# A change to a kernel

A Trainium2 kernel in raw Bass. Each change is traced through the code before it is run; then its result is given, and at the end why.

## The inputs

From the reference program:

~~~python
D_MODEL = 1024
BATCH = 1
SEQ = 128
DEPTH = 2
DEC_BATCH = 1
DEC_SEQ = 256
PAST_LEN = 128
GRID_W = 64
HEAD_DIM = 64
ROPE_BASE = 10000.0
QBLOCK = 128
A_HEADS = 8
A_KV_HEADS = 2
WINDOW = 128
B_HEADS = 8
B_DK = 64
B_DV = 64
RET_CHUNK = 128
C_HEADS = 16
NB_ROWS = 8
NB_COLS = 16
D_FF = 2816
N_EXPERTS = 8
TOP_K = 2
D_FF_EXPERT = 2816
N_EVEN = (DEPTH + 1) // 2
N_ODD = DEPTH // 2
EPS = 1e-6
NEG = -1e30
A_Q = A_HEADS * HEAD_DIM
A_KV = A_KV_HEADS * HEAD_DIM
B_QK = B_HEADS * B_DK
B_V = B_HEADS * B_DV
IN_EVEN = A_Q + 2 * A_KV + 2 * B_QK + 2 * B_V
MIX_EVEN = A_Q + B_V
C_W = C_HEADS * HEAD_DIM
kernel_name = 'hybrid_diffusion_prefix_step'
_drawn_inputs = setup_inputs
def setup_inputs(seed: int = 0) -> dict:
    key = jax.random.key(seed)
    ks = jax.random.split(key, 32)
    def nrm(i, shape, scale):
        return jax.random.normal(ks[i], shape, jnp.float32) * scale
    D = D_MODEL
    base = jnp.asarray(np.log(2.0 ** (5 + np.arange(B_HEADS)) - 1.0), jnp.float32)
    return {
        'x_prompt': nrm(0, (BATCH, SEQ, D), 1.0),
        'x_sample': nrm(1, (DEC_BATCH, DEC_SEQ, D), 1.0),
        'cache_a_k': nrm(2, (DEC_BATCH, N_EVEN, PAST_LEN, A_KV_HEADS, HEAD_DIM), 1.0),
        'cache_a_v': nrm(3, (DEC_BATCH, N_EVEN, PAST_LEN, A_KV_HEADS, HEAD_DIM), 1.0),
        'state_ret_fwd': nrm(4, (DEC_BATCH, N_EVEN, B_HEADS, B_DK, B_DV), 1.0),
        'state_ret_bwd': nrm(5, (DEC_BATCH, N_EVEN, B_HEADS, B_DK, B_DV), 1.0),
        'cache_c_k': nrm(6, (DEC_BATCH, N_ODD, PAST_LEN, C_HEADS, HEAD_DIM), 1.0),
        'cache_c_v': nrm(7, (DEC_BATCH, N_ODD, PAST_LEN, C_HEADS, HEAD_DIM), 1.0),
        'c': nrm(8, (DEC_BATCH, D), 1.0),
        'c_ctx': nrm(9, (D,), 1.0),
        'mod_w': nrm(10, (DEPTH, D, 6 * D), D ** -0.5),
        'mod_b': nrm(11, (DEPTH, 6 * D), 0.02),
        'norm1_g': 1.0 + nrm(12, (DEPTH, D), 0.02),
        'norm2_g': 1.0 + nrm(13, (DEPTH, D), 0.02),
        'final_g': 1.0 + nrm(14, (D,), 0.02),
        'ev_w_in': nrm(15, (N_EVEN, D, IN_EVEN), D ** -0.5),
        'ev_w_out': nrm(16, (N_EVEN, MIX_EVEN, D), MIX_EVEN ** -0.5),
        'ev_sink': nrm(17, (N_EVEN, A_HEADS), 0.5),
        'ev_ret_logit_fwd': base + nrm(18, (N_EVEN, B_HEADS), 0.1),
        'ev_ret_logit_bwd': base + nrm(19, (N_EVEN, B_HEADS), 0.1),
        'ev_ffn_w_gu': nrm(20, (N_EVEN, D, 2 * D_FF), D ** -0.5),
        'ev_ffn_w_down': nrm(21, (N_EVEN, D_FF, D), D_FF ** -0.5),
        'od_w_qkv': nrm(22, (N_ODD, D, 3 * C_W), D ** -0.5),
        'od_w_out': nrm(23, (N_ODD, C_W, D), C_W ** -0.5),
        'od_rpb': nrm(24, (N_ODD, C_HEADS, 2 * NB_ROWS - 1, 2 * NB_COLS - 1), 0.1),
        'od_w_router': nrm(25, (N_ODD, D, N_EXPERTS), D ** -0.5),
        'od_moe_w_gu': nrm(26, (N_ODD, N_EXPERTS, D, 2 * D_FF_EXPERT), D ** -0.5),
        'od_moe_w_down': nrm(27, (N_ODD, N_EXPERTS, D_FF_EXPERT, D), D_FF_EXPERT ** -0.5),
    }
def setup_inputs(seed=0):
    import zlib
    import numpy as np
    out = dict(_drawn_inputs(seed))
    spreads = {}
    factors = {'final_g': 7.888, 'ev_sink': 8.0, 'od_rpb': 3.055}
    for name, (base, spread) in spreads.items():
        noise = np.random.default_rng([zlib.crc32(name.encode()), seed]).standard_normal(out[name].shape)
        drawn = base * np.exp(spread * noise) if base else spread * noise
        out[name] = jnp.asarray(drawn.astype(out[name].dtype))
    for name, factor in factors.items():
        out[name] = (out[name] * factor).astype(out[name].dtype)
    return out
~~~

## The kernel

This version passes the check below. Parts that the changes do not touch are left out, as marked.

~~~python
from contextlib import ExitStack
import numpy as np
import concourse.bass as bass
from concourse import mybir
F32 = mybir.dt.float32
F32R = mybir.dt.float32r
I32 = mybir.dt.int32
U32 = mybir.dt.uint32
ALU = mybir.AluOpType
ACT = mybir.ActivationFunctionType
AX = mybir.AxisListType.X
P = 128
D = 1024
KD = D // P
T = 3
DH = 64
GRID_W = 64
# ... lines 18 to 20 left out
C_W = C_HEADS * DH
# ... lines 22 to 25 left out
FF = 2816
E = 8
# ... lines 28 to 32 left out
BLK = 1024
SB = 4
FS = 512
NS = -(-FF // FS)
FF_PH = []
for _s in range(NS):
    for _g in range(2):
        _n = min(FS, FF - _s * FS)
        _j = FF_PH[-1][2] + FF_PH[-1][3] if FF_PH else 0
        FF_PH.append((_s, _g, _j, KD * _n // BLK, _s * FS, _n))
GB = FF_PH[-1][2] + FF_PH[-1][3]
# ... lines 44 to 46 left out
OV = 32
CAP = P + OV
XT = 2
FAR = 1 << 20
# ... lines 51 to 66 left out
assert EB % RM == 0 and T * P - CAP <= XT * P
assert IN_EVEN % 512 == 256 and EB % RAW == 0 and EB % HL == 0 and (MOD_STEP * SB) % RAW == 0
PADW = 127
# ... lines 70 to 76 stand in the diff
    _at += _n
NCONST = _at
def constants():
    c = np.zeros((P, NCONST), np.float32)
    def put(name, a):
        o, n = CONSTS[name]
        c[:, o:o + n] = np.asarray(a, np.float64).reshape(P, n)
    i = np.arange(P)
    put("ident", np.eye(P))
    put("ones", np.ones((P, P)))
# ... lines 87 to 92 stand in the diff
        for r in rows:
            sel[:, r, m] = 1
    put("sel", sel.reshape(P, 4 * P))
    nf = DH // 4
    inv = 10000.0 ** (-np.arange(nf, dtype=np.float32) / np.float32(nf))
    t = np.arange(2 * P)
    ang = np.stack([(t // GRID_W)[:, None] * inv, (t % GRID_W)[:, None] * inv], 1).astype(np.float32)
    cos, sin = np.cos(ang), np.sin(ang)
    put("ropec", np.concatenate([cos, cos], -1).reshape(2, P, DH).transpose(1, 0, 2))
    put("ropes", np.concatenate([-sin, sin], -1).reshape(2, P, DH).transpose(1, 0, 2))
    m0 = np.zeros((P, 2, 3 * P))
    m0[:, 0, 2 * P:] = np.where(i[None, :] + P - i[:, None] <= P, 0, NEG)
# ... lines 105 to 111 left out
    put("decay_at", np.tile(np.concatenate([i + 1, P - i]), (P, 1)))
    put("kcol", np.stack([P - 1 - i, i], 1))
    cq = i % GRID_W
    ck = np.arange(GRID_W)
    start = np.clip(cq - NB_COLS // 2, 0, GRID_W - NB_COLS)
    ok = (ck[None] >= start[:, None]) & (ck[None] < start[:, None] + NB_COLS)
    put("cmask", np.where(ok, 0, NEG))
    return c
def build(nc, a, outs):
    (x_prompt, x_sample, cache_a_k, cache_a_v, st_f, st_b, cache_c_k, cache_c_v, c_in, c_ctx, mod_w, mod_b,
     norm1_g, norm2_g, final_g, w_in, w_out0, sink, lg_f, lg_b, w_gu, w_down, w_qkv, w_out1, rpb, w_router,
     moe_gu, moe_down, const) = a
# ... lines 124 to 129 stand in the diff
            return ctx.enter_context(nc.semaphore(name))
        top = [0]
        def sb(name, shape, dt=F32, at=None):
            n = 4 * int(np.prod(shape[1:]))
            n = (n + 31) // 32 * 32
            o = top[0] if at is None else at
            h = nc.alloc_sbuf_tensor_at(name, shape, dt, offset=o)
            if at is None:
                top[0] = o + n
            return h
# ... lines 140 to 158 left out
        orow = sb("orow", [P, 2, T], U32)
# ... lines 160 to 171 left out
        oF = sb("oF", [P, DB, OV])
        oT = sb("oT", [P, KD, OV])
        eg = sb("eg", [P, FS])
        og = sb("og", [P, P])
        y_hi_t = sb("y_hi_t", [P, D], F32R)
        y_lo_t = sb("y_lo_t", [P, D], F32R)
        yo = sb("yo", [P, 2 * P])
# ... lines 179 to 184 stand in the diff
        top[0] = act_at + 12 * 1024
        wr = sb("wr", [P, KD, E])
        wr_hi = sb("wr_hi", [P, KD, E], F32R)
        wr_lo = sb("wr_lo", [P, KD, E], F32R)
        logits = sb("logits", [P, T, E])
        best = sb("best", [P, T, 8])
        best_i = sb("best_i", [P, T, 8], U32)
# ... lines 192 to 224 left out
        more = sb("more", [P, NCONST - CONSTS["ropec"][0]])
# ... lines 226 to 259 left out
        cm = sb("cm", [P, GRID_W])
        assert max(ff_top, top0, top[0], moe_top) <= nc.sbuf_usable_end, (ff_top, top0, top[0], nc.sbuf_usable_end)
        ps = ctx.enter_context(nc.psum_tensor("ps", [P, 8, 512], F32))
        def cst(name):
            o, n = CONSTS[name]
            base = CONSTS["ropec"][0]
            return keep[:, o:o + n] if o < base else more[:, o - base:o - base + n]
        ident = cst("ident")
        cs_by_k = cs4[:, 0:4 * KD].rearrange("p (k c) -> p k c", c=4)
        w_loaded = [sem(f"w_loaded{i}") for i in range(RAW)]
        hi_done = sem("hi_done")
        lo_done = sem("lo_done")
# ... lines 272 to 278 stand in the diff
        mg_v = sem("mg_v")
# ... lines 280 to 295 left out
        h_rows = sem("h_rows")
# ... lines 297 to 318 left out
        at_zs = sem("at_zs")
# ... lines 320 to 326 stand in the diff
        kdup_v = sem("kdup_v")
# ... lines 328 to 340 left out
        mix_done = sem("mix_done")
# ... lines 342 to 348 stand in the diff
        c1_in = sem("c1_in")
# ... lines 350 to 359 left out
        e_gu = sem("e_gu")
# ... lines 361 to 366 stand in the diff
        yo_out = sem("yo_out")
# ... lines 368 to 371 left out
        x_ga = sem("x_ga")
# ... lines 373 to 396 left out
        oh_v = sem("oh_v")
# ... lines 398 to 400 left out
        oht_ps = sem("oht_ps")
        oht_ev = sem("oht_ev")
# ... lines 403 to 481 left out
        TURN[GB + 3] = NS - 1
        def turned_at(b, nt):
            return [(TURN[b], t) for t in range(min(nt, 2)) if b in TURN] + \
                   [(TURN[b - 1], 2) for _ in range(nt - 2) if b - 1 in TURN]
# ... lines 486 to 494 stand in the diff
        block = ctx.enter_context(nc.Block())
        @block.sync
        def _(sp):
            def load(b, src):
                sp.wait_ge(lo_done, b + 1)
                view = rawb[:, slot_r(b), :]
                if len(src.shape) == 3:
                    view = view.rearrange("p (k n) -> p k n", n=src.shape[2])
                sp.dma_start(view, src).then_inc(w_loaded[slot_r(b)], 16)
# ... lines 504 to 506 left out
            def load_chunks(ch, w):
                for bs, o, n in ch:
                    rows = BLK // n
# ... lines 510 to 513 left out
            def load_ff(b0, gu, down):
                guv = kn(gu)
                for s, g, j, k, o, n in FF_PH:
                    rows = BLK // n
# ... lines 518 to 522 left out
            with sp.Fori(0, MOD_CH // MOD_STEP) as it:
                for c in range(MOD_STEP):
                    for i in range(SB):
# ... lines 526 to 528 left out
                        sp.dma_start(rawb[:, j % RAW, :].rearrange("p (k n) -> p k n", n=512),
                                     mw[:, 2 * i:2 * i + 2, bass.ds(col, 512)]).then_inc(w_loaded[j % RAW], 16)
# ... lines 531 to 540 left out
            with sp.Fori(0, E) as e:
                gu = kn(moe_gu[0, bass.ds(e, 1)].rearrange("e d n -> (e d) n"))
                down = moe_down[0, bass.ds(e, 1)].rearrange("e d n -> (e d) n")
                for s, g, j0, nb, o, n in FF_PH:
                    rows = BLK // n
# ... lines 546 to 550 left out
                for j in range(DB):
                    sp.wait_ge(m_free, e * EB + (GB + j + 1))
                    sp.dma_start(moe_raw(GB + j), down[j * P:(j + 1) * P, :]).then_inc(m_ld[(GB + j) % RM], 16)
        @block.gpsimd
        def _(pool):
            pool.dma_start(crow[0:8, :], c_ctx.rearrange("(k p) -> k p", p=P)).then_inc(crow_in, 16)
            pool.dma_start(crow[8:16, :], c_in[0].rearrange("(k p) -> k p", p=P)).then_inc(crow_in, 16)
            nkeep = CONSTS["ropec"][0]
            pool.dma_start(keep[:, :], const[:, 0:nkeep]).then_inc(keep_in, 16)
# ... lines 560 to 562 left out
            o1 = CONSTS["ones"][0]
            pool.wait_ge(mr_z, 1)
# ... lines 565 to 571 stand in the diff
            for d, src in enumerate((lg_f, lg_b)):
                pool.dma_start(lg[:, 1 + d, :], src[0].partition_broadcast(P)).then_inc(lg_in, 16)
                for u in range(2):
                    pool.dma_start(lg[DH * u:DH * (u + 1), 0, 4 * d:4 * d + 4],
                                   src[0].rearrange("(i u) -> u i", u=2)[u].partition_broadcast(DH),
                                   allow_slow_non_contiguous=True).then_inc(lg_in, 16)
# ... lines 578 to 584 stand in the diff
            pool.dma_start(padded.rearrange("(h r) c -> h r c", r=DR)[:, :, 48:48 + 2 * NB_COLS - 1],
                           rpb[0][:, NB_ROWS - 4:NB_ROWS + 3, :]).then_inc(pad_in, 16)
            def norm_rows(n):
# ... lines 588 to 592 left out
                for q in range(3):
                    c0 = lay * 6 * D + (3 * half + q) * D
                    pool.dma_start(mrow[32 * q + 4:32 * q + 5, :], mod_b[lay:lay + 1, c0 - lay * 6 * D:c0 - lay * 6 * D + D])\
# ... lines 596 to 603 left out
            def norm_mods(n):
                for q in range(3):
                    c0 = (n // 2) * 6 * D + (3 * (n % 2) + q) * D
                    pool.dma_start(mrow[32 * q:32 * q + 4, :], mods[:, c0:c0 + D]).then_inc(m_in, 16)
# ... lines 608 to 630 left out
            pool.wait_ge(x_upd, 12)
# ... lines 632 to 642 stand in the diff
                for qt in range(2):
                    for rq in range(2):
                        for u in range(2):
                            row = (2 * i + u) * DR + 3 - (2 * qt + rq)
                            src = bass.AP(padded.tensor, row * PADW, [[1, GRID_W], [PADW, 4], [1, GRID_W]])
                            pool.dma_start(bmr[GRID_W * rq:GRID_W * (rq + 1), i % 2, 2 * qt + u, :, :], src)\
                                .then_inc(bm_in[i % 2], 16)
            bias_load(0)
            for i in range(8):
# ... lines 652 to 656 left out
                v = bm[:, i % 2, :, :, P:].rearrange("p a b (k c) -> p (a b) k c", c=GRID_W)
                m = cm[:, :].unsqueeze(1).unsqueeze(1).to_broadcast([P, 4, 4, GRID_W])
                nc.gpsimd.tensor_tensor(v, bmr[:, i % 2, :, :, ::-1], m, ALU.add).then_inc(bm_ok, 1)
# ... lines 660 to 662 left out
            pool.wait_ge(stored, 16 * 8)
# ... lines 664 to 673 stand in the diff
                                   yo[g * OV:(g + 1) * OV, :]).then_inc(yo_out, 16)
            pool.wait_ge(yo_out, 64 * E)
            pool.wait_ge(routed, 2)
            for c in range(2):
                for t in range(T):
                    pool.indirect_dma_start(oy[:, c, t, :], None, over,
                                            bass.IndirectOffsetOnAxis(ap=orow[:, c, t:t + 1], axis=0),
                                            bounds_check=E * OV - 1, oob_is_err=False).then_inc(oy_in, 16)
            for t in range(T):
                pool.wait_ge(h_rows, 13 + t)
# ... lines 684 to 687 left out
        def _(pe):
# ... lines 689 to 720 left out
            def norm(n, turn):
                norm_bc(n)
                turn_in(turn, lambda t, k: h[:, t, k * P:(k + 1) * P], lambda t: pe.wait_ge(h_rows, T * n + t + 1))
# ... lines 724 to 738 left out
            def dense(ch, base, gates=None, before_last=None):
                for c, (bs, o, n) in enumerate(ch):
# ... lines 741 to 744 left out
                    rows = BLK // n
                    for i, b in enumerate(bs):
                        pe.wait_ge(lo_done, b + 1 + RAW)
                        for kk in range(rows):
                            k = i * rows + kk
                            for t in range(T):
# ... lines 751 to 753 left out
                                mm = mm3(ps[:, idx % 6, 0:n], hT_hi[:, k, t * P:(t + 1) * P],
                                         hT_lo[:, k, t * P:(t + 1) * P], wblk(whi, b, n)[:, kk, :],
                                         wblk(wlo, b, n)[:, kk, :], k == 0, k == KD - 1)
# ... lines 757 to 759 left out
            def prep(lay, i):
                p0, proj = (4, proj1) if lay else (0, proj0)
# ... lines 762 to 768 stand in the diff
                        pe.wait_ge(at_kT, ki)
                    for c in range(4):
                        if lay == 0:
                            src = kdup[:, c, P * ki:P * (ki + 1)]
                        else:
                            src = (ck1[:, P * i:P * (i + 1)], proj[:, 1, C_W + P * i:C_W + P * (i + 1)],
                                   proj[:, 2, C_W + P * i:C_W + P * (i + 1)],
                                   proj[:, 0, C_W + P * i:C_W + P * (i + 1)])[c]
                        mm = nc.tensor.transpose(ps[:, kb, c * P:(c + 1) * P], src, ident)
# ... lines 778 to 909 left out
            def feed(nt, b0):
# ... lines 911 to 923 left out
                for s, g, j, nb, o, n in FF_PH:
                    rows = BLK // n
# ... lines 926 to 938 left out
                for j in range(DB):
                    begin(GB + j)
                    w_hi, w_lo = (wblk(w, b0 + GB + j, 512) for w in (whi, wlo))
                    for t in range(nt):
                        if j == 0:
                            pe.wait_ge(sg_a, T * NS)
                            if t:
                                pe.wait_ge(gu_v, T * (NS - 1) + 2 * t - 1)
                        if j % 4 == 0:
                            pe.wait_ge(ft_lo, T * (j // 4) + t + 1)
                        for half in range(2):
                            mm = mm3(ps[:, 2 * t + half, :], fT_hi[:, j, t * P:(t + 1) * P],
# ... lines 951 to 968 stand in the diff
                yc = slice(512 * half, 512 * (half + 1))
                nc.tensor.matmul(o, ohT[:, m * P:(m + 1) * P], y_hi_t[:, yc], start=True, stop=False)
                return nc.tensor.matmul(o, ohT[:, m * P:(m + 1) * P], y_lo_t[:, yc], start=False, stop=True)
            def scatter_last(e, i, within=True):
                if i == 0:
                    pe.wait_ge(y_lo, e + 1)
                if i == 4 and within:
                    pe.wait_ge(e_flo, e * NS + 1)
                if isinstance(e, int) or i > 1:
                    pe.wait_ge(sc_v, e * 6 + max(i - 1, 0))
# ... lines 979 to 985 stand in the diff
                pe.wait_ge(ga_lo, e * 2 + 2)
                def turn(s):
                    pe.wait_ge(e_gu, e * NS + (s + 1))
                    if s < 2:
                        pe.wait_ge(sc_v, e * 6 + 3 * (s + 1))
                    else:
                        pe.wait_ge(e_flo, e * NS + (s - 1))
                    for c in range(WIDTH[s] // P):
                        mm = nc.tensor.transpose(ps[:, 6 + s % 2, c * P:(c + 1) * P], eg[:, c * P:(c + 1) * P], ident)
                    if more:
                        if s:
                            pe.wait_ge(e_fhi, e * NS + s)
                        mm = nc.tensor.transpose(ps[:, 3, P:2 * P], og[:, :], ident)
                    mm.then_inc(e_ft, 1)
                def begin(b):
# ... lines 1001 to 1013 stand in the diff
                    pe.wait_ge(lo_done, e * EB + (B_MOE + b + 1 + RAW))
                for s, g, j0, nb, o, n in FF_PH:
                    rows = BLK // n
                    for i in range(nb):
                        b = j0 + i
                        begin(b)
                        for kk in range(rows):
                            k = i * rows + kk
                            if k == 0 and s:
                                pe.wait_ge(e_gu if g else e_sg, e * NS + s)
                            mm = mm3(ps[:, g, 0:n], eT_hi[:, k, :], eT_lo[:, k, :], moe_cols(whi, b, n)[:, kk, :],
                                     moe_cols(wlo, b, n)[:, kk, :], k == 0, k == KD - 1,
                                     None if more or kk else m_free)
                        mm.then_inc(pe_used, 1)
                    if more:
# ... lines 1029 to 1031 left out
                        if g and s:
                            pe.wait_ge(e_fhi, e * NS + s)
# ... lines 1034 to 1040 left out
                for j in range(DB):
                    b = GB + j
                    begin(b)
                    if j == 0:
                        pe.wait_ge(e_sg, e * NS + NS)
                    if j % 4 == 0:
                        pe.wait_ge(e_flo, e * NS + (j // 4 + 1))
                    w_hi, w_lo = (moe_cols(w, b, 512) for w in (whi, wlo))
                    for half in range(2):
                        mm = mm3(ps[:, 4 + half, :], eF_hi[:, j, :], eF_lo[:, j, :], w_hi[:, half, :], w_lo[:, half, :],
                                 j == 0, j == DB - 1, None if more or half else m_free)
                    mm.then_inc(pe_used, 1)
                    if more and (j % 4 == 3 or j == DB - 1):
                        for jj in range(j // 4 * 4, j + 1):
                            for q in range(4):
                                mm = nc.tensor.matmul(ps[q * OV:(q + 1) * OV, 2, 0:2 * P], oF[:, jj, :],
                                                      moe_raw(GB + jj)[:, q * 2 * P:(q + 1) * 2 * P], start=(jj == 0),
                                                      stop=(jj == DB - 1))
                        mm.then_inc(m_free, j % 4 + 1)
            def extra(e, p):
                def at(n, v):
                    return e * (XT * n) + p * n + v
# ... lines 1063 to 1069 stand in the diff
                pe.wait_ge(x_glo, at(2, 2))
                pe.wait_ge(x_otv, at(1, 1))
                for s, g, j0, nb, o, n in FF_PH:
                    rows = BLK // n
                    for i in range(nb):
                        b = j0 + i
                        pe.wait_ge(x_lo, at(EB, b + 1 + RAW))
                        for kk in range(rows):
                            k = i * rows + kk
# ... lines 1079 to 1082 left out
                    if g:
                        pe.wait_ge(x_gu, at(NS, s + 1))
# ... lines 1085 to 1087 left out
                        pe.wait_ge(x_flo, at(NS, s + 1))
# ... lines 1089 to 1103 left out
            nc.tensor.transpose(ps[:, 6, 0:16], crow[:, :], ident[0:16, 0:16]).then_inc(cc_t, 1)
            pe.wait_ge(cs_lo, 1)
            with pe.Fori(0, MOD_CH // MOD_STEP) as it:
                for c in range(MOD_STEP):
                    for i in range(SB):
# ... lines 1109 to 1112 left out
                        for kk in range(2):
# ... lines 1114 to 1116 left out
                            mm = nc.tensor.matmul(ps[:, c, :], cs4[:, 4 * k:4 * k + P], wblk(wlo, j, 512)[:, kk, :],
                                                  start=False, stop=(k == KD - 1))
# ... lines 1119 to 1123 left out
            dense(IN_CH, 0, 1)
# ... lines 1125 to 1131 stand in the diff
                    proj0[:, t, O_QR + P * (k - 4):O_QR + P * (k - 3)], lambda t: pe.wait_ge(mix_done, t + 1))
# ... lines 1133 to 1145 left out
            for t in range(T):
                for k in range(KD):
                    mm = mm3(ps[:, t, 0:E], hT_hi[:, k, t * P:(t + 1) * P], hT_lo[:, k, t * P:(t + 1) * P],
                             wr_hi[:, k, :], wr_lo[:, k, :], k == 0, k == KD - 1)
# ... lines 1150 to 1152 left out
            for t in range(T):
                for m in range(t + 1):
                    mm = nc.tensor.matmul(ps[:, 3 + t, 0:E], cst("before") if m == t else cst("ones"), msk[:, m, :],
                                          start=(m == 0), stop=(m == t))
            for m in range(T):
                mm = nc.tensor.matmul(ps[:, 6, 0:E], cst("ones"), msk[:, m, :], start=(m == 0), stop=(m == T - 1))
# ... lines 1159 to 1164 stand in the diff
                n_tok = pe.value_load(counts[0:1, bass.ds(e, 1)], min_val=0, max_val=T * P)
# ... lines 1166 to 1173 left out
            with pe.If(most < CAP + 1):
                pe.nop()
# ... lines 1176 to 1188 left out
        def _(act):
# ... lines 1190 to 1348 left out
            def expert(e):
# ... lines 1350 to 1358 left out
                for b in range(EB):
                    conv(e * EB + b + HL)
                    if b in TURN:
                        s, n = TURN[b], WIDTH[TURN[b]]
                        act.wait_ge(e_ft, e * NS + s + 1)
# ... lines 1364 to 1376 left out
                    if b == OH_TURN:
                        act.wait_ge(oht_ps, e + 1)
                        nc.scalar.activation(ohT[:, :], ps[:, 6, 0:T * P], ACT.Copy).then_inc(oht_ev, 1)
# ... lines 1380 to 1382 left out
            def extra(e, p):
# ... lines 1384 to 1399 left out
                for half in range(2):
                    act.wait_ge(x_ga, at(2, half + 1))
# ... lines 1402 to 1411 left out
                for s, g, j0, nb, o, n in FF_PH:
# ... lines 1413 to 1417 left out
                    else:
                        act.wait_ge(x_ft, at(NS, s + 1))
# ... lines 1420 to 1502 left out
        def _(dve):
# ... lines 1504 to 1511 left out
            def norm_rows(n):
                dve.wait_ge(nsq, T * (n + 1))
                nc.vector.tensor_scalar(st[:, 3:6], st[:, 0:3], 1.0 / D, EPS, ALU.mult, ALU.add).then_inc(nms, 1)
# ... lines 1515 to 1518 left out
                for t in range(T):
# ... lines 1520 to 1525 left out
                    if n == 4:
                        ins.then_inc(h_rows, 1)
                        continue
                    chain(ins)
                    nc.vector.tensor_tensor(h[:, t, :], h[:, t, :], ps[:, 4 * kind + 2:4 * kind + 4, :]
                                            .rearrange("p a n -> p (a n)"), ALU.add).then_inc(h_rows, 1)
# ... lines 1532 to 1556 left out
            def add_to_x(t, cols, src):
                chain(nc.vector.tensor_tensor(tmp_w[:, t, cols], src, gate[:, min(t, 1), cols], ALU.mult))
# ... lines 1559 to 1566 stand in the diff
                if c == 1:
                    dve.wait_ge(tb_a, 1)
                    chain(nc.vector.tensor_tensor(logd[:, :, :], logd[:, :, :], lgt[:, :, :], ALU.subtract))
                    for d in range(2):
                        ins = nc.vector.tensor_scalar(kdec[:, d, :], logd[:, 1 + d, :], cst("kcol")[:, d:d + 1], None,
# ... lines 1572 to 1577 left out
                if c == 4:
# ... lines 1579 to 1581 left out
                    for z, (d, t) in enumerate(((0, 0), (0, 1), (1, 0), (1, 2))):
                        nc.vector.tensor_tensor(kd[:, z, :].rearrange("p (n d) -> p n d", d=DH),
                                                proj0[:, t, O_KR:O_VR].rearrange("p (n d) -> p n d", d=DH),
# ... lines 1585 to 1591 stand in the diff
                    return cst(name).unsqueeze(1).to_broadcast([P, h1 - h0, P])
                chain(nc.vector.tensor_tensor(dm[:, h0:h1, :], dm[:, h0:h1, :], over_heads("is_ahead"), ALU.mult))
                chain(nc.vector.tensor_tensor(dm2[:, h0:h1, :], dm2[:, h0:h1, :], over_heads("is_behind"), ALU.mult))
                chain(nc.vector.tensor_tensor(dm[:, h0:h1, :], dm[:, h0:h1, :], dm2[:, h0:h1, :], ALU.add))
            def rotary(t):
# ... lines 1597 to 1599 left out
                cos = cst("ropec").rearrange("p (t d) -> p t d", t=2)[:, t - 1].unsqueeze(1).to_broadcast([P, nh, DH])
# ... lines 1601 to 1603 left out
                s4 = cst("ropes").rearrange("p (t a b) -> p t a b", t=2, a=4)[:, t - 1]
                for q in range(2):
                    sn = s4[:, q::2, :].unsqueeze(1).to_broadcast([P, nh, 2, DH // 4])
                    chain(nc.vector.tensor_tensor(r4[:, :, q::2, :], v4[:, :, 1 - q::2, :], sn, ALU.mult))
# ... lines 1608 to 1614 stand in the diff
                                          s3.unsqueeze(2).to_broadcast([P, 2, 2, DH])).then_inc(kdup_v, 1)
            def attention(lay):
                npair, u0, m0 = (4, 0, 0) if lay == 0 else (8, 24, 12)
                proj = proj0 if lay == 0 else proj1
                def scaled(n):
# ... lines 1620 to 1628 left out
                    else:
# ... lines 1630 to 1633 left out
                        nc.vector.scalar_tensor_tensor(out=s_sc[:, g % 2, :], in0=ps[:, g % 2, 0:w], scalar=SCALE,
                                                       in1=mask, op0=ALU.mult, op1=ALU.add).then_inc(at_sc, 1)
# ... lines 1636 to 1643 left out
                    if lay == 0 and u == 1:
                        dve.wait_ge(at_m, g + 1)
                        nc.vector.tensor_tensor(a_es[:, m % 3, :], a_neg[:, m % 3, :], sinks[:, 0, 2 * i:2 * i + 2],
                                                ALU.add).then_inc(at_zs, 1)
# ... lines 1648 to 1661 left out
                for n in range(N + 3):
# ... lines 1663 to 1667 left out
                        group_norm(n)
# ... lines 1669 to 1675 stand in the diff
                                              .to_broadcast([P, 8, DH]), ALU.mult))
                dve.wait_ge(u_ps, 4)
                for d, z in ((0, 1), (1, 3)):
                    nc.vector.tensor_tensor(SS[:, d, :, :], SS[:, d, :, :],
                                            ps[:, 4 + z, 0:4 * DH].rearrange("p (a b) -> p a b", b=DH), ALU.add).then_inc(ss_v, 1)
# ... lines 1681 to 1707 left out
            def group_norm(n):
# ... lines 1709 to 1712 left out
                elif n < 2 * T:
                    dve.wait_ge(gn_q, n - T + 1)
                    nc.vector.tensor_reduce(gst[:, 1, n - T, :], heads(gn2[:, n - T, :]), AX, ALU.add).then_inc(gn_q, 1)
# ... lines 1716 to 1749 left out
            def one_hot(e):
# ... lines 1751 to 1756 stand in the diff
                nc.vector.tensor_tensor(eT_lo[sl], ps[:, 6 + half, :].rearrange("p (k n) -> p k n", n=P),
                                        eT_hi[sl].bitcast(F32), ALU.subtract).then_inc(ga_lo, 1)
            def scattered(e, i):
# ... lines 1760 to 1762 left out
                nc.vector.scalar_tensor_tensor(out=acc[:, m, cols], in0=ps[:, 6 + half, :], scalar=comb[:, m, e:e + 1],
                                               in1=acc[:, m, cols], op0=ALU.mult, op1=ALU.add).then_inc(sc_v, 1)
# ... lines 1765 to 1768 left out
            def expert(e):
# ... lines 1770 to 1773 left out
                for b in range(EB):
                    conv(e * EB + b + HL)
                    if b in TURN:
                        s, n = TURN[b], WIDTH[TURN[b]]
                        dve.wait_ge(e_fhi, e * NS + s + 1)
                        nc.vector.tensor_tensor(eF_lo[:, 4 * s:4 * s + n // P, :],
                                                ps[:, 6 + s % 2, 0:n].rearrange("p (c m) -> p c m", m=P),
                                                eF_hi[:, 4 * s:4 * s + n // P, :].bitcast(F32), ALU.subtract).then_inc(e_flo, 1)
                    if b in U_END:
                        s, n = U_END[b], WIDTH[U_END[b]]
                        dve.wait_ge(pe_used, B_MOE + e * EB + b + HL)
                        dve.wait_ge(e_sg, e * NS + s + 1)
# ... lines 1786 to 1789 left out
                        split_y(e)
# ... lines 1791 to 1798 stand in the diff
            def extra(e, p):
# ... lines 1800 to 1802 left out
                for m in range(T):
                    ins = nc.vector.tensor_scalar(oh[:, m, 0:P], cst("slots")[:, 0:P], xpos[:, m:m + 1], None, ALU.is_equal)
                ins.then_inc(x_oh, 1)
                dve.wait_ge(x_oh, at(1, 1))
                nc.vector.tensor_scalar(xpos[:, :], xpos[:, :], -1.0 * P, None, ALU.add).then_inc(x_xp, 1)
# ... lines 1808 to 1816 left out
                for s, g, j0, nb, o, n in FF_PH:
                    for b in range(j0, j0 + nb):
                        conv(b)
                    if g:
                        dve.wait_ge(x_pe, at(EB, j0 + nb + HL))
                        dve.wait_ge(x_sg, at(NS, s + 1))
                        nc.vector.tensor_tensor(eg[:, 0:n], eg[:, 0:n], ps[:, 1, 0:n], ALU.mult).then_inc(x_gu, 1)
                        dve.wait_ge(x_fhi, at(NS, s + 1))
# ... lines 1825 to 1832 left out
                for i in range(6):
# ... lines 1834 to 1836 left out
                    nc.vector.scalar_tensor_tensor(out=acc[:, m, cols], in0=ps[:, 6 + half, :],
                                                   scalar=comb[:, m, bass.ds(e + 1, 1)], in1=acc[:, m, cols],
                                                   op0=ALU.mult, op1=ALU.add).then_inc(x_scv, 1)
            def route():
# ... lines 1841 to 1850 left out
                    chain(nc.vector.tensor_scalar(m1[:, t, :], cst("experts"), best_f[:, t, 0:1], None, ALU.is_equal))
                    chain(nc.vector.tensor_scalar(m2[:, t, :], cst("experts"), best_f[:, t, 1:2], None, ALU.is_equal))
                nc.vector.tensor_tensor(msk[:, :, :], m1[:, :, :], m2[:, :, :], ALU.add).then_inc(rt_v, 1)
# ... lines 1854 to 1875 left out
            def over_rows():
# ... lines 1877 to 1889 left out
                nc.vector.tensor_scalar(orow[:, :, :], orf[:, :, :], 1.0 * FAR, None, ALU.add).then_inc(routed, 1)
# ... lines 1891 to 1941 left out
            norm(3, 5)
# ... lines 1943 to 1948 stand in the diff
                ahead_moe[0] += 1
# ... lines 1950 to 1958 left out
            with dve.If(most < CAP + 1):
                dve.nop()
            with dve.Else():
                with dve.Fori(0, E) as e:
# ... lines 1963 to 1968 left out
                    with dve.Else():
                        nc.vector.tensor_scalar(xpos[:, :], posm[:, :, bass.ds(e, 1)].rearrange("p t o -> p (t o)"), -1.0 * CAP,
                                                None, ALU.add).then_inc(x_xp, 1)
# ... lines 1972 to 1977 left out
            for t in range(T):
# ... lines 1979 to 1982 left out
                nc.vector.tensor_tensor(x[:, t, :], x[:, t, :], acc[:, t, :], ALU.add).then_inc(x_upd, 1)
# ... lines 1984 to 2000 left out
        args.append(nc.dram_tensor(name, a.shape, mybir.dt.from_np(a.dtype), kind="ExternalInput").ap())
# ... lines 2002 to 2005 left out
~~~

## The check

Each version is built for the chip and then run in the instruction-level simulator with its race detector on. The run must end, and the outputs must be finite and agree with the reference within bounds. A version can fail by a data race, a semaphore race, a deadlock, NaN or inf, wrong values, a read of memory that it has not written, or a refusal by the build. The simulator fills memory that was never written with NaN and refuses most reads of bytes that still belong to an earlier tile.

## Change 1, to the kernel above

~~~diff
--- before.py
+++ after.py
@@ -70,7 +70,7 @@
 DR = 7
 CONSTS = {}
 _at = 0
-for _name, _n in (("ident", P), ("ones", P), ("before", P), ("slots", CAP), ("experts", E), ("orow", E), ("sel", 4 * P),
+for _name, _n in (("ident", P), ("ones", P), ("before", P), ("slots", CAP), ("experts", E), ("orow", E), ("tok", T), ("sel", 4 * P),
                   ("ropec", 2 * DH), ("ropes", 2 * DH), ("mask0", 2 * 3 * P), ("ahead", P), ("behind", P),
                   ("is_ahead", P), ("is_behind", P), ("decay_at", 2 * P), ("kcol", 2), ("cmask", GRID_W)):
     CONSTS[_name] = (_at, _n)
@@ -87,6 +87,7 @@
     put("before", i[:, None] < i[None, :])
     put("slots", np.tile(np.arange(CAP), (P, 1)))
     put("experts", np.tile(np.arange(E), (P, 1)))
+    put("tok", (np.arange(T)[None, :] * P + i[:, None]) - FAR)
     put("orow", np.tile(np.arange(E) * OV - P - FAR, (P, 1)))
     sel = np.zeros((4, 32, 4, P))
     for m, rows in enumerate(((0, 2, 4), (1, 3, 4), (0, 2, 4, 5), (1, 3, 4, 5))):
@@ -124,6 +125,7 @@
     y_prompt, y_sample, new_a_k, new_a_v, new_f, new_b, new_c_k, new_c_v = outs
     mods = nc.dram_tensor("mods_scratch", [4, 2 * MOD_CH * 512], F32).ap()
     over = nc.dram_tensor("over_scratch", [E * OV, D], F32).ap()
+    rows = nc.dram_tensor("rows_scratch", [T * P, D], F32).ap()
     padded = nc.dram_tensor("rpb_scratch", [C_HEADS * DR, PADW], F32).ap()
     with ExitStack() as ctx:
         def sem(name):
@@ -179,6 +181,9 @@
         oh = sb("oh", [P, T, CAP])
         ohT = sb("ohT", [P, T * P], F32R)
         xpos = sb("xpos", [P, T])
+        gidx = sb("gidx", [P, 2], U32)
+        hg = sb("hg", [P, D])
+        hgo = sb("hgo", [P, D])
         oy = sb("oy", [P, 2, T, D], at=top[0])
         rawx = sb("rawx", [P, RM - RAW, BLK])
         moe_top = top[0] + 4 * BLK
@@ -272,7 +277,6 @@
         pe_used = sem("pe_used")
         x_in = sem("x_in")
         keep_in = sem("keep_in")
-        more_in = sem("more_in")
         crow_in = sem("crow_in")
         g_in = sem("g_in")
         m_in = sem("m_in")
@@ -320,7 +324,6 @@
         at_done = sem("at_done")
         kv_in = sem("kv_in")
         lg_in = sem("lg_in")
-        s0_in = sem("s0_in")
         tb_a = sem("tb_a")
         tb_v = sem("tb_v")
         kd_v = sem("kd_v")
@@ -342,7 +345,6 @@
         pad_z = sem("pad_z")
         pad_in = sem("pad_in")
         pad_out = sem("pad_out")
-        cm_in = sem("cm_in")
         bm_z = sem("bm_z")
         bm_in = [sem("bm_in0"), sem("bm_in1")]
         bm_ok = sem("bm_ok")
@@ -361,6 +363,12 @@
         e_ft = sem("e_ft")
         e_fhi = sem("e_fhi")
         e_flo = sem("e_flo")
+        row_out = sem("row_out")
+        hg_z = sem("hg_z")
+        gi_ps = sem("gi_ps")
+        gi_v = sem("gi_v")
+        hg_in = sem("hg_in")
+        hgo_in = sem("hgo_in")
         go_ps = sem("go_ps")
         go_ev = sem("go_ev")
         yo_ev = sem("yo_ev")
@@ -486,9 +494,10 @@
         WIDTH = {ph[0]: ph[5] for ph in FF_PH}
         Y_LAST = 1
         SCATTER = {b: i for i, b in enumerate((4, 6, 8, 13, 15, 17))}
-        OH_TURN = GB + 5
-        ONE_HOT = GB + 10
-        GATHER = {GB + 12: 0, GB + 14: 1}
+        OH_TURN = GB + 1
+        ONE_HOT = GB + 2
+        INDEX = GB + 5
+        GATHER = {GB + 13: 0, GB + 15: 1}
         GROUPS = {n: min(4, n // P) for n in WIDTH.values()}
         GN_ROOT = 12
         GM_DONE = [0, T * len(IN_CH)]
@@ -565,7 +574,7 @@
             for q in range(3):
                 pool.dma_start(mrow[32 * q + 5:32 * q + 6, :].rearrange("p (a b) -> p a b", b=P),
                                const[0:8, o1:o1 + P].unsqueeze(0)).then_inc(ones_in, 16)
-            pool.dma_start(more[:, :], const[:, nkeep:NCONST]).then_inc(more_in, 16)
+            pool.dma_start(more[:, :], const[:, nkeep:NCONST]).then_inc(kv_in, 16)
             pool.dma_start(ck0[:, :], cache_a_k[0, 0].rearrange("t h d -> t (h d)")).then_inc(kv_in, 16)
             pool.dma_start(cv0[:, :], cache_a_v[0, 0].rearrange("t h d -> t (h d)")).then_inc(kv_in, 16)
             pool.dma_start(sinks[:, 0, :], sink[0].partition_broadcast(P)).then_inc(kv_in, 16)
@@ -578,7 +587,7 @@
             for d, src in enumerate((st_f, st_b)):
                 for u in range(2):
                     pool.dma_start(S0[DH * u:DH * (u + 1), d, :, :],
-                                   src[0, 0].rearrange("(i u) k v -> u k i v", u=2)[u]).then_inc(s0_in, 16)
+                                   src[0, 0].rearrange("(i u) k v -> u k i v", u=2)[u]).then_inc(lg_in, 16)
             pool.wait_ge(pad_z, 1)
             pool.dma_start(padded, padrow[:, :]).then_inc(pad_out, 16)
             pool.wait_ge(pad_out, 16)
@@ -632,11 +641,11 @@
             pool.dma_start(ck1[:, :], cache_c_k[0, 0].rearrange("t h d -> t (h d)")).then_inc(c1_in, 16)
             pool.dma_start(cv1[:, :], cache_c_v[0, 0].rearrange("t h d -> t (h d)")).then_inc(c1_in, 16)
             oc = CONSTS["cmask"][0]
-            pool.dma_start(cm[:, :], const[:, oc:oc + GRID_W]).then_inc(cm_in, 16)
+            pool.dma_start(cm[:, :], const[:, oc:oc + GRID_W]).then_inc(c1_in, 16)
             for r in range(2):
                 nc.gpsimd.memset(bm[:, r, :, :, 0:P], 0.0).then_inc(bm_z, 1)
             pool.wait_ge(pad_in, 16)
-            pool.wait_ge(cm_in, 16)
+            pool.wait_ge(c1_in, 48)
             def bias_load(i):
                 if i >= 2:
                     pool.wait_ge(bm_ok, i - 1)
@@ -664,10 +673,24 @@
             pool.wait_ge(x_upd, 18)
             pool.dma_start(wr[:, :, :], kn(w_router[0]), allow_slow_non_contiguous=True).then_inc(wr_in, 16)
             pool.wait_ge(gate_ps, 4)
+            nc.gpsimd.memset(hg[:, :], 0.0)
+            nc.gpsimd.memset(hgo[:, :], 0.0).then_inc(hg_z, 1)
+            for t in range(T):
+                pool.wait_ge(h_rows, 10 + t)
+                pool.dma_start(rows[t * P:(t + 1) * P, :], h[:, t, :]).then_inc(row_out, 16)
             nc.gpsimd.memset(acc[:, :, :], 0.0).then_inc(acc_z, 1)
-            pool.wait_ge(h_rows, 12)
             pool.dma_start(gbc[:, :], final_g.partition_broadcast(P)).then_inc(g_in, 16)
+            def gather_rows(e):
+                pool.wait_ge(gi_v, e + 1)
+                pool.indirect_dma_start(hg[:, :], None, rows, bass.IndirectOffsetOnAxis(ap=gidx[:, 0:1], axis=0),
+                                        bounds_check=T * P - 1, oob_is_err=False).then_inc(hg_in, 16)
+                pool.indirect_dma_start(hgo[0:OV, :], None, rows, bass.IndirectOffsetOnAxis(ap=gidx[0:OV, 1:2], axis=0),
+                                        bounds_check=T * P - 1, oob_is_err=False).then_inc(hgo_in, 16)
+            pool.wait_ge(hg_z, 1)
+            pool.wait_ge(row_out, 48)
+            gather_rows(0)
             for e in range(E):
+                gather_rows(e + 1)
                 pool.wait_ge(yo_ev, e + 2)
                 for g in range(4):
                     pool.dma_start(over[e * OV:(e + 1) * OV, g * 2 * P:(g + 1) * 2 * P],
@@ -762,7 +785,7 @@
                 kb, qb = (6, 7) if lay and i == 0 else (4, 5)
                 if lay and i == 0:
                     pe.wait_ge(gm_ev, GM_DONE[1] + 3 * T)
-                    pe.wait_ge(c1_in, 32)
+                    pe.wait_ge(c1_in, 48)
                 if lay == 1 or i % 2 == 0:
                     ki = i // 2 if lay == 0 else 2 + i
                     if ki:
@@ -951,18 +974,28 @@
                                      fT_lo[:, j, t * P:(t + 1) * P], w_hi[:, half, :], w_lo[:, half, :],
                                      j == 0, j == DB - 1)
                     mm.then_inc(pe_used, 1)
+            def index():
+                for w, c in ((P, 0), (OV, 1)):
+                    for m in range(T):
+                        mm = nc.tensor.matmul(ps[0:w, 6, c:c + 1], oh[:, m, P * c:P * c + w], cst("tok")[:, m:m + 1],
+                                              start=(m == 0), stop=(m == T - 1))
+                return mm
             def gather(half):
+                for c in range(4):
+                    k = 4 * half + c
+                    mm = nc.tensor.transpose(ps[:, 6 + half, c * P:(c + 1) * P], hg[:, k * P:(k + 1) * P], ident)
+                return mm
+            def gather_over():
+                for k in range(KD):
+                    mm = nc.tensor.matmul(ps[:, 3, 2 * P + k * OV:2 * P + (k + 1) * OV], hgo[:, k * P:(k + 1) * P],
+                                          ident[:, 0:OV], start=True, stop=True)
+                return mm
+            def gather_all(half):
                 for c in range(4):
                     k = 4 * half + c
                     for m in range(T):
                         mm = nc.tensor.matmul(ps[:, 6 + half, c * P:(c + 1) * P], h[:, m, k * P:(k + 1) * P],
                                               oh[:, m, 0:P], start=(m == 0), stop=(m == T - 1))
-                return mm
-            def gather_over():
-                for k in range(KD):
-                    for m in range(T):
-                        mm = nc.tensor.matmul(ps[:, 3, 2 * P + k * OV:2 * P + (k + 1) * OV], h[:, m, k * P:(k + 1) * P],
-                                              oh[:, m, P:CAP], start=(m == 0), stop=(m == T - 1))
                 return mm
             def scatter(m, half):
                 o = ps[:, 6 + half, :]
@@ -979,7 +1012,7 @@
                 scatter(i // 2, i % 2).then_inc(sc_ps, 1)
             def expert(e, more):
                 if more:
-                    pe.wait_ge(oh_v, e + 1)
+                    pe.wait_ge(hgo_in, e * 16 + 16)
                     gather_over().then_inc(go_ps, 1)
                 else:
                     pe.sem_inc(go_ps, 1)
@@ -1001,13 +1034,20 @@
                     if b in SCATTER:
                         scatter_last(e, SCATTER[b])
                     if b == OH_TURN:
-                        pe.wait_ge(e_flo, e * NS + NS)
+                        pe.wait_ge(e_flo, e * NS + NS - 1)
                         for m in range(T):
                             mm = nc.tensor.transpose(ps[:, 6, m * P:(m + 1) * P], oh[:, m, 0:P], ident)
                         mm.then_inc(oht_ps, 1)
-                    if b in GATHER:
+                    if b == INDEX:
                         pe.wait_ge(oht_ev, e + 1)
                         pe.wait_ge(oh_v, e + 2)
+                        index().then_inc(gi_ps, 1)
+                    if b in GATHER:
+                        if not GATHER[b]:
+                            pe.wait_ge(gi_v, e + 2)
+                            pe.wait_ge(hg_in, e * 16 + 32)
+                        else:
+                            pe.wait_ge(e_flo, e * NS + NS)
                         gather(GATHER[b]).then_inc(ga_ps, 1)
                     if b in TURN:
                         turn(TURN[b])
@@ -1063,7 +1103,7 @@
                 pe.wait_ge(x_scv, at(6, 1))
                 pe.wait_ge(x_oh, at(1, 1))
                 for half in range(2):
-                    gather(half).then_inc(x_ga, 1)
+                    gather_all(half).then_inc(x_ga, 1)
                 for m in range(T):
                     mm = nc.tensor.transpose(ps[:, 0, m * P:(m + 1) * P], oh[:, m, 0:P], ident)
                 mm.then_inc(x_ot, 1)
@@ -1125,7 +1165,7 @@
             retention()
             pe.wait_ge(rope_done, 2)
             pe.wait_ge(kdup_v, 4)
-            pe.wait_ge(kv_in, 48)
+            pe.wait_ge(kv_in, 64)
             attention(0)
             pe.wait_ge(at_done, 12)
             turn_in(1, lambda t, k: proj0[:, t, P * k:P * (k + 1)] if k < 4 else
@@ -1159,6 +1199,9 @@
             mm.then_inc(pos_ps, 1)
             pe.wait_ge(routed, 1)
             pe.wait_ge(oh_v, 1)
+            index().then_inc(gi_ps, 1)
+            pe.wait_ge(gi_v, 1)
+            pe.wait_ge(hg_in, 16)
             for half in range(2):
                 gather(half).then_inc(ga_ps, 1)
             with nc.Fori(0, E, engines=(mybir.EngineType.PE,), hint_back_edge=True) as e:
@@ -1559,8 +1602,8 @@
                 nc.vector.tensor_tensor(x[:, t, cols], x[:, t, cols], tmp_w[:, t, cols], ALU.add).then_inc(x_upd, 1)
             def tables(c):
                 if c == 0:
-                    dve.wait_ge(lg_in, 96)
-                    dve.wait_ge(more_in, 16)
+                    dve.wait_ge(lg_in, 160)
+                    dve.wait_ge(kv_in, 64)
                     nc.vector.scalar_tensor_tensor(out=lgt[:, :, :], in0=lg[:, :, :], scalar=-1.0, in1=lg[:, :, :],
                                                    op0=ALU.mult, op1=ALU.max).then_inc(tb_v, 1)
                     chain(nc.vector.tensor_scalar(logd[:, :, :], lg[:, :, :], 0.0, None, ALU.min))
@@ -1585,7 +1628,7 @@
                                                 kdec[:, d, :].unsqueeze(2).to_broadcast([P, 8, DH]), ALU.mult)\
                             .then_inc(kd_v, 1)
                 if c == 5:
-                    dve.wait_ge(kv_in, 48)
+                    dve.wait_ge(kv_in, 64)
                     chain(nc.vector.tensor_scalar(sinks[:, 1, :], sinks[:, 0, :], -1.0, None, ALU.mult))
             def both_decays(h0, h1):
                 def over_heads(name):
@@ -1608,7 +1651,7 @@
                 nc.vector.tensor_tensor(proj0[:, t, 0:nh * DH], rot[:, 0, :], rot[:, 1, :], ALU.add).then_inc(rope_done, 1)
                 dve.wait_ge(rope_done, t)
             def double_keys():
-                dve.wait_ge(kv_in, 48)
+                dve.wait_ge(kv_in, 64)
                 for c, src in enumerate((ck0[:, :], proj0[:, 1, O_KA:O_VA], proj0[:, 2, O_KA:O_VA], proj0[:, 0, O_KA:O_VA])):
                     s3 = src.rearrange("p (g d) -> p g d", g=2)
                     nc.vector.tensor_copy(kdup[:, c, :].rearrange("p (g u d) -> p g u d", g=2, u=2),
@@ -1669,7 +1712,7 @@
                     if n == 2:
                         ahead.to((B_OUT0, B_OUT1)[lay] + HL)
             def retention():
-                dve.wait_ge(s0_in, 64)
+                dve.wait_ge(lg_in, 160)
                 chain(nc.vector.tensor_tensor(SS[:, :, :, :].rearrange("p a b d -> p (a b) d"),
                                               S0[:, :, :, :].rearrange("p a b d -> p (a b) d"),
                                               cdec[:, :, :].rearrange("p a b -> p (a b)").unsqueeze(2)
@@ -1751,6 +1794,12 @@
                 for m in range(T):
                     ins = nc.vector.tensor_scalar(oh[:, m, :], cst("slots"), posm[:, m, e:e + 1], None, ALU.is_equal)
                 ins.then_inc(oh_v, 1)
+            def row_index(e):
+                if e:
+                    dve.wait_ge(hgo_in, 16 * e)
+                dve.wait_ge(gi_ps, e + 1)
+                nc.vector.tensor_scalar(gidx[0:OV, 1:2], ps[0:OV, 6, 1:2], 1.0 * FAR, None, ALU.add)
+                nc.vector.tensor_scalar(gidx[:, 0:1], ps[:, 6, 0:1], 1.0 * FAR, None, ALU.add).then_inc(gi_v, 1)
             def gathered(half, n):
                 dve.wait_ge(ga_hi, n)
                 sl = (slice(None), slice(4 * half, 4 * half + 4), slice(None))
@@ -1791,8 +1840,10 @@
                     if b in SCATTER:
                         scattered(e, SCATTER[b])
                     if b == ONE_HOT:
-                        dve.wait_ge(oht_ev, e + 1)
+                        dve.wait_ge(oht_ps, e + 1)
                         one_hot(e + 1)
+                    if b == INDEX:
+                        row_index(e + 1)
                     if b in GATHER:
                         gathered(GATHER[b], e * 2 + 3 + GATHER[b])
                 conv((e + 1) * EB + HL)
@@ -1943,6 +1994,7 @@
             nc.vector.memset(posm[:, :, E:], 0.0)
             route()
             one_hot(0)
+            row_index(0)
             ahead_moe = [0]
             while ahead_moe[0] < HL:
                 moe_lo(dve, ahead_moe[0])
~~~

### Trace

1. The hunks in order.
- `CONSTS` gains `tok` (T=3 columns) before `sel`, and `constants()` fills it with token − FAR.
- DRAM `rows` [384, 1024] is new.
- SBUF gains `gidx` [P,2] U32 and `hg`, `hgo` [P,1024].
- Semaphores `more_in`, `s0_in`, `cm_in` go; `row_out`, `hg_z`, `gi_ps`, `gi_v`, `hg_in`, `hgo_in` come.
- OH_TURN, ONE_HOT, INDEX become GB+1, GB+2, GB+5; GATHER becomes GB+13 and GB+15.
- Loads of `more`, S0 and `cm` move to `kv_in`, `lg_in`, `c1_in`.
- Pool zeroes `hg`/`hgo`, stores `h` into `rows`, and gathers rows per expert.
- PE: waits on `c1_in` and `kv_in`; `index` (bank 6), `gather` by transpose (banks 6, 7), `gather_over` (bank 3), `gather_all` for `extra`.
- DVE: merged waits, `row_index`, and ONE_HOT waits `oht_ps`.

2. Constants. `tok` is put as a [P,3] array. It precedes `ropec`, so `cst("tok")` falls in `keep`, which the load `const[:, 0:nkeep]` writes. Values −1048576 to −1048193 are exact in fp32. A filled slot sums one nonzero term; adding FAR gives the token. An empty slot gives 0+FAR = 1048576, above `bounds_check=T * P - 1`, so its row is skipped.

3. Merged counts. `kv_in`: `more`, `ck0`, `cv0`, `sinks` make 64. `lg_in`: 2×(16+32)=96 plus four S0 DMAs is 160. `c1_in`: `ck1`, `cv1`, `cm` make 48. Every printed waiter uses the full total, so no partial count is read, as the Trainium skill's DMA page warns against. The S0 DMAs are issued before `pad_z` is waited, so DVE at `tables(0)` does not block them. Left-out waiters cannot be checked.

4. The name `rows`. Do assignments such as `rows = BLK // n` shadow it? The printed ones are inside the sync and PE functions, hence local there. The pool function prints no assignment to `rows`, so it sees the DRAM tensor.

5. Space and aliasing. Growth is 4096+4096+32 bytes plus 12 or more for `keep`; the total cannot be formed because `act_at` and the earlier tiles are left out. Does the early memset of `hg` meet live bytes? Pool has waited `stored` 128, `x_upd` 18 and `gate_ps` 4, so layer-1 attention and its stores are over. The router tiles begin at `act_at + 12 * 1024`; whether they reach as far as `hg` rests on left-out tiles, but the printed ones are small (`wr` is 256 bytes per partition), and about 18 KiB of printed tiles (`oF` to `xpos`) precede `hg`. No overlap is shown.

6. Store and first gather. Norm 3 raises `h_rows` to 10, 11, 12; Pool waits `10 + t` before each store. Three DMAs share `row_out`, waited at 48, their full sum. `hg_z` sits on the second memset; each Q7 core runs its instructions in order and completion needs all eight, so the first memset is also over. Both DMAs into `hg` and `hgo` follow `pool.wait_ge(hg_z, 1)`. Rows 32..127 of `hgo` are zero, so the K=128 matmul in `gather_over` reads only written bytes. It yields hgo.T times `ident[:, 0:OV]`, a [128, 32] block, the shape wanted.

7. Prelude. PE waits `routed` 1 and `oh_v` 1 and writes bank 6. DVE `row_index(0)` waits `gi_ps` 1 and sets `gi_v` 1; Pool gathers; PE waits `hg_in` 16 and transposes. No cycle appears: Pool's row stores need only norm 3. `index` runs two groups in bank 6, one after the other; the second start clears bits, not the finished data in column 0.

8. Expert e=0, banks. GB is 5·8+4=44. At GB+1 PE waits `e_flo` ≥ 5, so turn 4 (bank 6) is evacuated; turn 5 uses bank 7. Could turn 4 stand at or after GB+1? TURN is left out except `TURN[GB + 3] = NS - 1`; phase 4 ends at block 40, so nothing points that way. At GB+5 PE waits `oht_ev` 1, so ACT has left bank 6, then indexes. At GB+13 it waits `gi_v` 2 so DVE has left bank 6. At GB+15 `e_flo` 6 frees bank 7.

9. The weaker wait: does `one_hot(e + 1)` after `oht_ps` clobber anything? ACT reads PSUM, not `oh`; the transposes are the last PE reads of the old `oh`, and PE matmuls complete in order. DVE at GB+2 waits for PE at GB+1, which needs `e_flo` 5 from an earlier DVE turn and blocks already converted. PE then waits `oh_v` 2 before INDEX. `ohT` is rewritten after the scatters at b ≤ 17. This closes.

10. WAR on the gathered tiles, middle trip e=3. Pool's gather 4 waits `gi_v` 5, which follows `gi_ps` 5, which PE raises after its transposes of gather 3 and after `gather_over`. `hg` and `hgo` are free. `gidx`: DVE waits `hgo_in` 64, the four gathers 0..3; for the `hg` half, PE waited `hg_in` 64 before the transposes and so before `gi_ps` 5. Only one DMA per semaphore is then in flight, so PE's `hg_in` 80 is met only by gather 4. When `more` is false, PE skips its `hgo_in` wait, yet DVE still bounds the count.

11. Pool order. `gather_rows(e + 1)` comes before `yo_ev` e+2. Could gather 4 be stuck behind `yo_ev` 4 of the preceding trip? That increment concerns expert 2's output, and PE finishes `mm` for it at the end of expert 2. The evacuating lines are left out, but nothing printed makes them need `gi_v` 5.

12. Stale rows. Skipped rows keep an earlier expert's finite row or zero. Their one-hot rows in `ohT` are zero, so the scatter multiplies finite values by zero. Rows of `over` without a token are not selected by `orow`. `extra` uses `gather_all` on `h`, rewritten only by norm 4; DVE's `hgo_in` waits follow Pool's `row_out` 48, so the stores have left `h`.

13. Last trip e=7. `one_hot(8)` reads `posm[:, :, E:]`, set to 0.0 before `route()`; if it still holds 0.0, all 384 tokens match slot 0. Column 0 at partition 0 would then become 73536 − 384·1048576, and after +FAR about −401,500,000, converted to U32. Wrapped modulo 2^32 it is about 3.89e9, out of bounds and skipped; saturated at 0 it fetches row 0; saturated high it is skipped. All leave finite data in `hg` that no expert output uses. A conversion that raised an error would fail; the Trainium skill does not say how the cast acts. The final gather does have its index: `gi_v` reaches 9 from PE's INDEX in trip 7, and PE's `hg_in` 144 is met. The last `hgo_in` goes unwaited, but nothing rewrites `hgo`, `gidx` or `rows` afterwards.

14. Weighing. Counts, banks and reuse close. Remaining risks are a possible negative index of the dummy expert, unprinted space, and unprinted waiters on the merged semaphores. The riskiest new access is the gather DMA overwriting `hg` after PE's transposes; `dve.wait_ge(gi_ps, e + 1)` followed by Pool's `pool.wait_ge(gi_v, e + 1)` closes it. The forecast is a pass.

Verdict before the run: it passes the check (chance of passing: 76 in 100).

### Result

The version passed the check. It also gave the right result on a Trainium2 chip.

## Why change 1 passed

A near version failed with a data race:

~~~text
RaceCondition: Single-core race (core 0)
WRITE(gidx_84) without proper synchronization with prior op READ(gidx_84) that updates hgo_in to 48, but this WRITE only waited on hgo_in >= 32.
Prior Instruction I-1426 :  PL DMACopy out=[dt.float32@hgo_86_set:[[1024, 32], [1, 1024]]] in=[dt.float32@rows_scratch_set:[[1024, 384], [1, 1024]], dt.uint32@gidx_84_set+1:[[2, 32], [1, 1]], R[Pool_val_383_1424]] queue=qPoolDynamic mode=Copy oob_is_err=False cce_op=AluOpType.bypass single_packet=False ant_dge_precooked=False  update:S[hgo_in]+=16
[cut]
~~~

From that version to this one:

~~~diff
--- before.py
+++ after.py
@@ -691,6 +691,5 @@
             gather_rows(0)
             for e in range(E):
-                if e < E - 1:
-                    gather_rows(e + 1)
+                gather_rows(e + 1)
                 pool.wait_ge(yo_ev, e + 2)
                 for g in range(4):
@@ -989,6 +988,6 @@
             def gather_over():
                 for k in range(KD):
-                    mm = nc.tensor.transpose(ps[:, 3, 2 * P + k * OV:2 * P + (k + 1) * OV], hgo[0:OV, k * P:(k + 1) * P],
-                                             ident[0:OV, 0:OV])
+                    mm = nc.tensor.matmul(ps[:, 3, 2 * P + k * OV:2 * P + (k + 1) * OV], hgo[:, k * P:(k + 1) * P],
+                                          ident[:, 0:OV], start=True, stop=True)
                 return mm
             def gather_all(half):
@@ -1015,5 +1014,4 @@
                 if more:
                     pe.wait_ge(hgo_in, e * 16 + 16)
-                    pe.nop()
                     gather_over().then_inc(go_ps, 1)
                 else:
@@ -1798,4 +1796,6 @@
                 ins.then_inc(oh_v, 1)
             def row_index(e):
+                if e:
+                    dve.wait_ge(hgo_in, 16 * e)
                 dve.wait_ge(gi_ps, e + 1)
                 nc.vector.tensor_scalar(gidx[0:OV, 1:2], ps[0:OV, 6, 1:2], 1.0 * FAR, None, ALU.add)
~~~

The easiest place to break is `gidx`. Each gather issues two DMAs: one reads `gidx[:, 0:1]` and raises `hg_in`, the other reads `gidx[0:OV, 1:2]` and raises `hgo_in`. PE's waits on `hg_in` cover the first in every trip. PE waits on `hgo_in` only `if more:`; otherwise it does `pe.sem_inc(go_ps, 1)`. The Trainium skill's DMA page says that nothing orders DMAs across the 16 engines, and the `hgo` DMA is issued second, so `hg_in` proves nothing about the other read.

The line `dve.wait_ge(hgo_in, 16 * e)` in `row_index` closes this. The near version lacks it. Its message names I-1426, the `hgo` gather reading `gidx_84_set+1` and raising `hgo_in` to 48: the third gather, expert 2. The write is likely `row_index(3)`, in the trip of expert 2, with only 32 known; likely that trip took the branch without overflow. In the passing version it waits 48.

A second difference matters. The guard `if e < E - 1:` gives eight gathers, so `hg_in` ends at 128, while PE waits `e * 16 + 32`, 144 at e=7. The diff does not touch that wait, so by the code the near version would also hang there; its message reports only the race. The unconditional `gather_rows(e + 1)` supplies the ninth.

The trace in hindsight. The forecast was right. Step 10 decided it: "When `more` is false, PE skips its `hgo_in` wait, yet DVE still bounds the count", with 64 for `row_index(4)`. Step 13 rightly counted nine gathers, `gi_v` 9 and `hg_in` 144. Steps 3, 5, 8 and 11 rested partly on left-out waiters, addresses, `TURN` and the `yo_ev` increments. The pass settles the space, the unseen waiters and the dummy index in the simulator. Step 14 called the overwrite of `hg` the riskiest access; the near run shows that the write of `gidx` against the `hgo` DMA was the one at risk.

To carry over. When two indirect DMAs read one index tile and raise separate semaphores, check that the next write of that tile waits for both on every branch, including the branch where the consumer of one gather is skipped; then count the gathers against the last trip's wait.
